# A change to a kernel

A Trainium2 kernel in raw Bass. Each change is traced through the code before it is run; then its result is given, and at the end why.

## The inputs

From the reference program:

~~~python
D_MODEL = 1024
BATCH = 1
SEQ = 256
DEPTH = 2
MLA_HEADS = 4
MLA_NOPE = 128
MLA_ROPE = 64
MLA_V = 128
MLA_Q_RANK = 384
MLA_KV_RANK = 256
ROPE_THETA = 10000.0
DIFF_HEADS = 4
DIFF_QK = 64
DIFF_V = 2 * DIFF_QK
MIX_WIDTH = MLA_HEADS * MLA_V + DIFF_HEADS * DIFF_V
IN_SIZES = (MLA_Q_RANK, MLA_KV_RANK, MLA_ROPE,
            DIFF_HEADS * 2 * DIFF_QK, DIFF_HEADS * 2 * DIFF_QK, DIFF_HEADS * DIFF_V)
IN_COLS = MLA_Q_RANK + MLA_KV_RANK + MLA_ROPE + 3 * DIFF_HEADS * 2 * DIFF_QK
NUM_BUCKETS = 32
MAX_DISTANCE = 128
D_FF_DENSE = 2816
N_EXPERTS = 8
TOP_K = 2
D_FF_EXPERT = 3584
N_DENSE = (DEPTH + 1) // 2
N_MOE = DEPTH // 2
DN_ALPHA = (2 * DEPTH) ** 0.25
DN_BETA = (8 * DEPTH) ** -0.25
BLOCK_Q = 128
PLE_DIM = 256
N_EVEN = (DEPTH + 1) // 2
N_ODD = DEPTH // 2
RG_WIDTH = 512
RG_BLOCKS = 8
RG_BLOCK = RG_WIDTH // RG_BLOCKS
RG_CONV = 4
RG_C = 8.0
ML_HEADS = 4
ML_HEAD_DIM = 128
ML_WIDTH = ML_HEADS * ML_HEAD_DIM
ML_CONV = 4
ML_CHUNK = 64
AT_HEADS = 16
def setup_inputs(seed=0):
    out = dict(first_inputs(seed))
    for name, value in second_inputs(seed + 1).items():
        if name != "x":
            out[name + "_2"] = value
    return out
def setup_inputs(seed=0):
    import zlib
    import numpy as np
    out = dict(_drawn_inputs(seed))
    spreads = {}
    factors = {'mla_q_norm': 8.0,
     'mla_kv_norm': 8.0,
     'diff_lambda': 2.745,
     'diff_norm': 6.262,
     'norm_ple_2': 5.795,
     'rg_b_a_2': 8.0,
     'rg_b_x_2': 8.0,
     'ml_conv_b_2': 7.6,
     'at_q_norm_2': 8.0,
     'at_k_norm_2': 8.0,
     'at_sinks_2': 52.279,
     'ff_conv_b_2': 4.494}
    for name, (base, spread) in spreads.items():
        noise = np.random.default_rng([zlib.crc32(name.encode()), seed]).standard_normal(out[name].shape)
        drawn = base * np.exp(spread * noise) if base else spread * noise
        out[name] = __import__('jax').numpy.asarray(drawn.astype(out[name].dtype))
    for name, factor in factors.items():
        out[name] = (out[name] * factor).astype(out[name].dtype)
    return out
~~~

## The kernel

This version passes the check below. Parts that the changes do not touch are left out, as marked.

~~~python
import math
from contextlib import ExitStack
import numpy as np
import concourse.bass as bass
from concourse import mybir
ALU = mybir.AluOpType
ACT = mybir.ActivationFunctionType
F = mybir.dt.float32
I32 = mybir.dt.int32
FR = mybir.dt.float32r
AX = mybir.AxisListType.X
P = 128
STOP = 99
CAP = 128
# ... lines 15 to 30 left out
def offsets(table):
    at, out = 0, {}
# ... lines 33 to 36 left out
def const_array():
# ... lines 38 to 63 left out
    pos = np.arange(256, dtype=np.float32)
# ... lines 65 to 72 left out
    oh = np.zeros((32, 384))
    oh[bucket, 255 - n] = 1
    put("oh", oh)
    s4 = np.zeros((4, 4, P))
    for h in range(4):
        s4[h, h] = 1
# ... lines 79 to 83 left out
class Prog:
# ... lines 85 to 91 left out
    def sem(self, name):
        s = self.ctx.enter_context(self.nc.semaphore(name))
        self.count[s] = 0
        return s
    def fresh(self, tag):
        self.own = {e: self.sem(f"done_{e}{tag}") for e in "TVAG"}
    def wait(self, e, after):
        for t in after:
# ... lines 100 to 105 left out
            if self.known[e].get(s, 0) < v:
                self.known[e][s] = v
                self.q[e].append(("wait", s, v))
    def op(self, e, fn, args, after, kw=None, inc=True):
# ... lines 110 to 116 left out
    def dma(self, e, s, out, in_, after=()):
        self.wait(e, after)
        eng = {"S": self.nc.sync, "A": self.nc.scalar, "G": self.nc.gpsimd}[e]
        self.q[e].append(("op", eng.dma_start, (out, in_), {}, s, 16))
        self.count[s] += 16
        return (s, self.count[s])
# ... lines 123 to 148 left out
    def flush(self):
# ... lines 150 to 153 left out
        def _(e):
            self.run("T", self.q["T"])
        @block.vector
        def _(e):
            self.run("V", self.q["V"])
        @block.scalar
        def _(e):
            self.run("A", self.q["A"])
        @block.gpsimd
        def _(e):
            self.run("G", self.q["G"])
        @block.sync
        def _(e):
            self.run("S", self.q["S"])
def build(nc, d, out):
    plan = []
# ... lines 170 to 172 left out
    with ExitStack() as ctx:
        pr = Prog(nc, ctx)
        program(nc, ctx, pr, d, out, plan, [])
        pr.flush()
def program(nc, ctx, pr, d, out, plan, listed):
    def sb(name, shape, dt=F):
        return ctx.enter_context(nc.sbuf_tensor(name, shape, dt))
    V, A, G, T = nc.vector, nc.scalar, nc.gpsimd, nc.tensor
# ... lines 181 to 186 left out
    def mm(o, lhsT, rhs, start, stop, *after, inc=False, **kw):
        kw = dict(kw, start=start, stop=stop)
        return pr.op("T", T.matmul, (o, lhsT, rhs), after, kw, inc=inc)
    def act(o, i, func, *after, **kw):
        return pr.op("A", A.activation, (o, i, func), after, kw)
    def tt(o, x, y, op, *after):
        return v(V.tensor_tensor, (o, x, y, op), *after)
    def ts(o, x, s1, s2, op0, op1, *after):
        if op1 is None:
            return v(V.tensor_scalar, (o, x, s1, None, op0), *after)
        return v(V.tensor_scalar, (o, x, s1, s2, op0, op1), *after)
    def stt(o, x, s, y, op0, op1, *after):
        return v(V.scalar_tensor_tensor, (o, x, s, y, op0, op1), *after)
    def vcopy(o, i, *after):
        return v(V.tensor_copy, (o, i), *after)
    def acopy(o, i, *after):
        return act(o, i, ACT.Copy, *after)
    MUL, ADD, SUB, MAX, MIN = ALU.mult, ALU.add, ALU.subtract, ALU.max, ALU.min
# ... lines 205 to 208 left out
    X = sb("X", [P, 2, 1024])
    XT = sb("XT", [P, 8, 256])
# ... lines 211 to 214 left out
    XH = sb("xh", [P, 8, 256], FR)
    XL = sb("xl", [P, 8, 256], FR)
    YH = sb("yh", [P, 5, 256], FR)
    YL = sb("yl", [P, 5, 256], FR)
    Tz = sb("Tz", [P, 4, 256])
    CS = sb("CS", [P, 2, 256])
    SC = sb("SC", [P, 1024])
    AR = sb("arena", [P, AREA])
    PSM = ctx.enter_context(nc.psum_tensor("psum", [P, 8, 512], F))
    def C(name):
        o, n = coff[name]
        return CT[:, o:o + n]
    def S(name):
        o, n = soff[name]
        return SM[:, o:o + n]
    ident, ones = C("ident"), C("ones")[:, 0:128]
    class Area:
        at = 0
    def take(*shape):
        n = int(np.prod(shape))
        o = Area.at
        Area.at += n
        assert Area.at <= AREA, Area.at
        w = AR[:, o:o + n]
        if len(shape) == 2:
            return w.rearrange("p (a b) -> p a b", a=shape[0])
        if len(shape) == 3:
            return w.rearrange("p (a b c) -> p a b c", a=shape[0], b=shape[1])
        return w
# ... lines 244 to 246 left out
    def pair(fixed=None, hold=False):
        while fixed is None and turn[0] % 4 in held:
            turn[0] += 1
        i = turn[0] % 4 if fixed is None else fixed
        if fixed is None:
            turn[0] += 1
        if hold:
            held.add(i)
        return i, PSM[:, 2 * i:2 * i + 2, :].rearrange("p a b -> p (a b)"), free[2 * i] + free[2 * i + 1]
    def freed(i, *tokens):
        held.discard(i)
        free[2 * i] = list(tokens)
        free[2 * i + 1] = list(tokens)
    lanes = [[], []]
    def pump():
        for lane in lanes:
            while lane:
                try:
                    next(lane[0])
                    break
                except StopIteration:
                    lane.pop(0)
    def drain():
        while lanes[0] or lanes[1]:
            pump()
    raws = [(RAW[:, i, :], pr.sem(f"w{i}")) for i in range(NS)]
    ring = {"raws": list(raws), "raw": [[] for _ in range(NS)], "free": [[] for _ in range(NU)], "m": 0, "n": 0, "out": 0,
            "busy": [False] * NS, "used": 0, "fetched": 0, "ready": [], "half": None}
    def split(hi, lo, x, after, flo=()):
        th = act(hi, x, ACT.Copy, *after)
        tl = tt(lo, x, hi.bitcast(F), SUB, th, *flo)
        return th, tl
    def halves(v3, by):
        _, a, b = v3.shape
# ... lines 281 to 286 left out
    def fetch():
        src, shape, by = plan[ring["fetched"]]
        q = ring["m"] % len(ring["raws"])
        raw, sem = ring["raws"][q]
        ring["busy"][q] = True
        raw = raw[:, 0:shape[0] * shape[1]].rearrange("p (a b) -> p a b", a=shape[0])
        if by == "whole":
            t = pr.dma("S", sem, raw, src, ring["raw"][q])
# ... lines 295 to 299 left out
        if h == 0:
            ring["half"] = pr.dma("S", sem, raw, src, ring["raw"][q])
# ... lines 302 to 305 left out
        th, tl = split(hi, lo, halves(raw, by)[h], [ring["half"], ring["free"][s]])
# ... lines 307 to 313 left out
    def ahead():
        while (ring["out"] < NU and ring["fetched"] < len(plan) and plan[ring["fetched"]] is not None
               and (ring["half"] is not None or not ring["busy"][ring["m"] % len(ring["raws"])])):
            fetch()
    def load(src, shape, by="cols"):
        listed.append((src, shape, by))
        if plan is None:
            if by == "whole":
                return [(0, RAW[:, 0, 0:shape[0] * shape[1]].rearrange("p (a b) -> p a b", a=shape[0]), None)]
            return [(0, (unit_view(WH, 0, shape, by), unit_view(WL, 0, shape, by)), None) for _ in range(2)]
        ahead()
        n = 1 if by == "whole" else 2
        while len(ring["ready"]) < n:
            fetch()
        ring["used"] += 1
        return [ring["ready"].pop(0) for _ in range(n)]
    def more_raws(views):
        for i, v0 in enumerate(views):
            ring["raws"].append((v0, extra_sems[i]))
# ... lines 333 to 341 left out
    extra_sems = [pr.sem(f"v{i}") for i in range(4)]
    def boundary():
        listed.append(None)
        if plan is not None:
            assert plan[ring["fetched"]] is None and not ring["ready"]
            ring["used"] += 1
            ring["fetched"] += 1
    def release(s, *tokens):
        if plan is None:
            return
        if isinstance(s, tuple):
            ring["raw"][s[1]] = list(tokens)
            ring["busy"][s[1]] = False
            return
        ring["free"][s] = list(tokens)
        ring["out"] -= 1
    def cols(w, c0, n):
        return w[:, c0:c0 + n].rearrange("(k p) n -> p k n", p=P)
# ... lines 360 to 368 stand in the diff
    tP = pr.dma("A", s_p, POS[:, :], d["positions"].partition_broadcast(P))
# ... lines 370 to 377 stand in the diff
    def rsqrt(dst, val, w, *after):
        x1, hv = w
        t = ts(x1.bitcast(I32), val.bitcast(I32), 1, None, ALU.logical_shift_right, None, *after)
        t = ts(dst.bitcast(I32), x1.bitcast(I32), -1.0, float(0x5F3759DF), MUL, ADD, t)
        t2 = ts(hv, val, -0.5, None, MUL, None, *after)
        for _ in range(3):
            t = tt(x1, dst, dst, MUL, t)
            t = tt(x1, x1, hv, MUL, t, t2)
            t = stt(dst, x1, 1.5, dst, ADD, MUL, t)
        return t
    def log1p_neg_exp(dst, x, w, *after):
# ... lines 389 to 401 left out
    def row_scales(groups, inv_n, eps, heads, *after, at=256):
        w = len(groups) * heads
        i, ps, fr = pair()
# ... lines 405 to 412 left out
        tk = None
# ... lines 414 to 421 left out
        tk = rsqrt(r, val, (w1, w2), tk)
        return r.rearrange("p (t n) -> p t n", t=2), tk
    def spread(ps, r, n, heads, *after, inc=True):
        tk = None
        for t in range(2):
            m = P // heads
            for h in range(heads):
                c = heads * n + h
                tk = mm(ps[h * m:(h + 1) * m, t * P:(t + 1) * P], r[:, t, c:c + 1].to_broadcast([P, m]), ident,
                        True, True, *after, inc=inc and t == 1 and h == heads - 1)
        return tk
    def gemm_a(ps, w, c0, x, kn, *after, inc=True):
        tk = None
        for k in range(kn):
            wh, wl = w[0][:, k, c0:c0 + P], w[1][:, k, c0:c0 + P]
            mm(ps, wh, x[0][:, k, :], k == 0, False, *after, XW[k] if x is XX else None)
            mm(ps, wh, x[1][:, k, :], False, False)
            tk = mm(ps, wl, x[0][:, k, :], False, k == kn - 1, inc=inc and k == kn - 1)
        return tk
# ... lines 441 to 443 left out
        return mm(ps, x[1], w[0], False, last, inc=inc)
    def gemm_b2(ps2, srcs, n, x, k0s, *after):
        tk = None
        total = sum(k for _, k in srcs)
        kk = 0
        for src, kn in srcs:
            for s, w, t0 in load(src, (kn, n), "rows"):
                for k in range(kn // 2):
                    for t in range(2):
                        xs = tuple(h[:, k0s + kk, t * P:(t + 1) * P] for h in x)
                        tk = step_b(ps2[t], xs, (w[0][:, k, :], w[1][:, k, :]), kk == 0, kk == total - 1, t0, *after,
                                    XW[k0s + kk] if x is XX else None,
                                    inc=k == kn // 2 - 1 and t == 1)
                    kk += 1
                release(s, tk)
                pump()
        return tk
    def four_a(w, c0, x, *after):
        i, ps, fr = pair()
        tk = None
        for c in range(2):
            for n, (s, ww, t0) in enumerate(load(cols(w, c0 + c * 256, 256), (8, 256))):
                o = ps[:, (2 * c + n) * 256:(2 * c + n + 1) * 256]
                tk = gemm_a(o, ww, 0, x, 8, fr, t0, *after)
                release(s, tk)
        return i, ps, tk
    XX, YY = (XH, XL), (YH, YL)
    XW = [[] for _ in range(8)]
    def splits(src, k0, n, *after):
        o = []
        for k in range(k0, k0 + n, 2):
            th, tl = split(XH[:, k:k + 2, :], XL[:, k:k + 2, :], src[:, k:k + 2, :], after)
            XW[k] = XW[k + 1] = [th, tl]
            o += [th, tl]
        return o
    def to_xT(Z, tz, scale, bias, *after):
        outs = []
        for b in range(2):
            i, ps, fr = pair()
            tk = None
            for t in range(2):
                for k in range(4):
                    kk = 4 * b + k
# ... lines 487 to 490 left out
            for k in (0, 2, 1, 3):
                kk = 4 * b + k
                o, s = XT[:, kk, :], ps[:, k * 256:(k + 1) * 256]
                sc = scale[:, kk:kk + 1]
# ... lines 495 to 505 left out
    def layer_norm(banks, tb, gb, gT, bT, base, free_src):
# ... lines 507 to 509 left out
        Z = take(2, 1024)
# ... lines 511 to 523 left out
        else:
            Z = base
# ... lines 526 to 532 left out
        tXT = to_xT(Z, [z0, z1], gT, bT)
        y = []
        for t, z in ((0, z0), (1, z1)):
            u = g(G.tensor_tensor, (X[:, t, :], Z[:, t, :], LG[:, 0, :], MUL), z, gb)
            y.append(g(G.tensor_tensor, (X[:, t, :], X[:, t, :], LG[:, 1, :], ADD), u))
        return y, tXT
    def rms_in(tx, gT, *after):
        Z = take(2, 1024)
        va, rs, w1, w2 = (SC[:, o:o + 2] for o in (42, 44, 46, 48))
        ss = SC[:, 50:54].rearrange("p (t h) -> p t h", t=2)
        tk = []
        for t in range(2):
            for h in range(2):
                c = slice(h * 512, (h + 1) * 512)
                tk.append(act(Z[:, t, c], X[:, t, c], ACT.Square, tx[(2 * t + h) if len(tx) == 4 else t], *after,
                              accum_out=ss[:, t, h:h + 1]))
        x = tt(va, ss[:, :, 0], ss[:, :, 1], ADD, *tk)
        x = ts(va, va, 1.0 / 1024, 1e-6, MUL, ADD, x)
        x = rsqrt(rs, va, (w1, w2), x)
# ... lines 552 to 560 stand in the diff
        s_t = pr.sem("tz")
        y = pr.dma("S", s_t, d["scratch"], R4[0:4, :], [x])
        base = d["scratch"]
        y = pr.dma("S", s_t, TB, bass.AP(tensor=base.tensor, offset=base.offset, ap=[[1, P], [384, 4], [1, 256]]), [y])
        i, ps, fr = pair()
        for n in range(2):
            tk = mm(ps[:, n * 512:(n + 1) * 512], C("anti"), TB[:, 2 * n:2 * n + 2, :].rearrange("p a b -> p (a b)"),
                    True, True, fr, y, inc=n == 1)
        x = tt(Tz[:, :, :], ps.rearrange("p (h j) -> p h j", h=4), C("maskM").unsqueeze(1).to_broadcast([P, 4, 256]),
               ADD, tk)
        freed(i, x)
        return x
    def trig():
        pf, an, kk, rr = (take(256) for _ in range(4))
        x = vcopy(pf, POS[:, :], tP)
        x = ts(an, pf, C("invf"), None, MUL, None, x, tC)
        for n in range(2):
            y = ts(kk, an, 1.0 / (2 * math.pi), 0.25 if n == 0 else 0.0, MUL, ADD, x)
            y = ts(kk, kk, 12582912.0, -12582912.0, ADD, ADD, y)
            y = stt(rr, kk, -6.28125, an, MUL, ADD, y)
            y = stt(rr, kk, -0.0019340515136718750, rr, MUL, ADD, y)
            y = stt(rr, kk, -(2 * math.pi - 6.28125 - 0.0019340515136718750), rr, MUL, ADD, y)
            if n == 0:
                y = ts(rr, rr, math.pi / 2, None, ADD, None, y)
            y = ts(rr, rr, 3.1415925, -3.1415925, MIN, MAX, y)
            x = act(CS[:, n, :], rr, ACT.Sin, y)
        return x
    def soft(u, L, bias_ap, scale, tlog, psidx, ps, W, sink=None):
        base = 64 + 16 * (u % 8)
        nm, sm = SC[:, base:base + 4], SC[:, base + 4:base + 8]
        if sink is None:
            x = stt(L, ps, scale, bias_ap, MUL, ADD, tlog)
        else:
            for b in range(2):
                x = stt(L[:, 2 * b:2 * b + 2, :], ps[:, b], scale, bias_ap, MUL, ADD, tlog)
        freed(psidx, x)
        x = v(V.tensor_reduce, (nm, L, AX, MAX), x, negate=True)
        if sink is not None:
            x = tt(nm, nm, sink[0], MIN, x)
            sk = SC[:, base + 8:base + 12]
            y = tt(sk, nm, sink[1], ADD, x)
        tk = []
# ... lines 603 to 612 left out
        tk = None
# ... lines 614 to 619 left out
    def pT(u, parts, t, PT, W, *after):
        i, ps, fr = pair()
        tk = None
        nb = W // P
        for h in range(4):
            for kb in range(nb):
                o = ps[:, (h * nb + kb) * P:(h * nb + kb + 1) * P]
                for n, (L, D, tl) in enumerate(parts):
                    tk = mm(o, L[:, h, kb * P:(kb + 1) * P], D[:, h, :], n == 0, n == len(parts) - 1, fr, tl,
                            inc=(h == 3 and kb == nb - 1 and n == len(parts) - 1))
        src = ps[:, 0:4 * W].rearrange("p (h x) -> p h x", h=4)
        if W == P:
            x = [vcopy(PT[:, :, 0:W], src, tk, *after)]
        else:
            x = [vcopy(PT[:, 0:2, 0:W], src[:, 0:2, :], tk, *after), acopy(PT[:, 2:4, 0:W], src[:, 2:4, :], tk, *after)]
# ... lines 635 to 642 stand in the diff
        flat = "p a b -> p (a b)"
        QT, QR, KT, DQ, DK = take(4, 256), take(4, 256), take(4, 256), take(4, 256), take(4, 256)
        KR = take(256)
        VM, DV = take(2, 512), take(2, 512)
        CC = take(5, 256)
        MT = XT
        Ls = [take(4, 256) for _ in range(3)]
        SQ = AR[:, Area.at - 2048:Area.at - 768].rearrange("p (a b) -> p a b", a=5)
        SQ2 = Ls[0]
        Ds = [take(4, 128) for _ in range(3)]
        PTs = [take(4, 256)]
        lam = SC[:, 200:212]
# ... lines 655 to 661 stand in the diff
        i1, p1, k1 = four_a(w, 512, XX)
        iL, pL, fL = pair()
        kL = mm(pL[:, 0:2], C("ones")[0:64, 0:128], lam[0:64, 0:2], True, True, fL, x, inc=True)
        c1 = vcopy(CC[:, 4, :], p1[:, 0:256], k1)
        q1 = act(SQ[:, 4, :], CC[:, 4, :], ACT.Square, c1)
        KC = Ls[0][:, 0, :]
        ckr = tt(KC, p1[:, 256:512], C("cos1"), MUL, k1)
        cdq = acopy(DQ[:, 0:2, :].rearrange(flat), p1[:, 512:1024], k1)
        freed(i1, c1, ckr, cdq)
        x = act(lam[:, 2:4], pL[:, 0:2], ACT.Exp, kL)
        freed(iL, x)
        x = tt(lam[:, 4:5], lam[:, 3:4], lam[:, 2:3], SUB, x)
        tlam = ts(lam[:, 4:5], lam[:, 4:5], -lam0, None, ADD, None, x)
# ... lines 675 to 703 stand in the diff
            for m, (s5, w5, t5) in enumerate(load(cols(d[f"w_uq{l}"], n * 512, 512), (3, 512))):
                for c in range(2):
                    o = ps[:, (2 * m + c) * 256:(2 * m + c + 1) * 256]
                    tk = gemm_a(o, w5, c * P, YY, 3, fr, t5, tn, inc=c == 1)
                release(s5, tk)
            pp.append((i, ps, tk))
        (i6, p6, k6), (i7, p7, k7) = pp
        cq = acopy(QT.rearrange(flat), p6, k6)
        freed(i6, cq)
        cr = tt(QR, p7.rearrange("p (a b) -> p a b", a=4), C("cos1").unsqueeze(1).to_broadcast([P, 4, 256]), MUL, k7)
        freed(i7, cr)
        (s6, w6, t6), (s7, w7, t7) = load(cols(d[f"w_ukv{l}"], 0, 1024), (2, 1024))
        CK = (YH[:, 3:5, :], YL[:, 3:5, :])
        i8, p8, f8 = pair()
# ... lines 718 to 730 left out
        def logits_mla(u, t, L, D):
            W = P * (t + 1)
            i, ps, fr = pair()
            tk = None
            for h in range(4):
                o = ps[:, h * W:(h + 1) * W]
                mm(o, QT[:, h, t * P:(t + 1) * P], KT[:, h, 0:W], True, False, fr, cq, ck)
                tk = mm(o, QR[:, h, t * P:(t + 1) * P], KR[:, 0:W], False, True, cr, ckr, inc=h == 3)
            m = C("maskM")[:, 256 - W:256].unsqueeze(1).to_broadcast([P, 4, W])
            r, z = soft(u, L[:, :, 0:W], m, (192) ** -0.5, tk, i, ps[:, 0:4 * W].rearrange("p (h x) -> p h x", h=4), W)
            return [(L, D, diags(D, r, None, z))], W, t, 0
        def logits_diff(u, t, c, L, D):
            W = P * (t + 1)
            i, ps, fr = pair()
            tk = None
            for h in range(4):
                o = ps[:, h * W:(h + 1) * W]
                tk = mm(o, DQ[64 * c:64 * c + 64, h, t * P:(t + 1) * P], DK[64 * c:64 * c + 64, h, 0:W], True, True,
                        fr, cdq, x2, y2, x5, inc=h == 3)
            r, z = soft(u, L[:, :, 0:W], Tz[:, :, 256 - W:256], 0.125, tk, i,
                        ps[:, 0:4 * W].rearrange("p (h x) -> p h x", h=4), W)
            return L, D, diags(D, r, None if c == 0 else nlam, z, tlam)
        mt = {}
        def finish(u):
            parts, W, t, base = u
            PT = PTs[0]
            x = pT(0, parts, t, PT, W, state.get("pt"))
            i, ps, fr = pair()
            tk = None
            VV = VM if base == 0 else DV
            for h in range(4):
                for kb in range(W // P):
                    tk = mm(ps[:, h * P:(h + 1) * P], VV[:, kb, h * P:(h + 1) * P], PT[:, h, kb * P:(kb + 1) * P],
                            kb == 0, kb == W // P - 1, fr, x, cv, cdv, inc=(h == 3 and kb == W // P - 1))
            state["pt"] = tk
# ... lines 766 to 798 stand in the diff
        tks = {}
        for g0 in range(0, kn, 2):
            units = load(rows(w, g0, 2), (2, 1024), "rows")
            last = g0 == kn - 2
            if g0 == kn // 2:
                drain()
            order = ([(k, t, h) for t in range(2) for h in range(2) for k in range(2)] if last else
                     [(k, t, h) for k in range(2) for t in range(2) for h in range(2)])
            for k, t, h in order:
                s, ww, t0 = units[k]
                kk = g0 + k
                tks[(t, h)] = step_b(pp[t][1][:, h * 512:(h + 1) * 512], tuple(q[:, kk, t * P:(t + 1) * P] for q in x),
                                     tuple(q[:, 0, h * 512:(h + 1) * 512] for q in ww), kk == 0, kk == kn - 1, t0, fr,
                                     XW[kk] if x is XX else None, inc=k == 1 if last else (t == 1 and h == 1))
# ... lines 813 to 819 left out
    def ffn(wg, wu, wd, nf, hidden):
# ... lines 821 to 823 left out
        def down(j, hT, th):
            last = 2 * j == nf - 2
            units = load(rows(wd, 2 * j, 2), (2, 1024), "rows")
# ... lines 827 to 841 left out
        for j in range(nf // 2):
            i = 2 + j % 2
            _, ps, fr = pair(i)
# ... lines 845 to 856 left out
    def swiglu_hidden(HT, TH):
        def f(j, ps, tk, i):
# ... lines 859 to 865 left out
            th, tl = split(hh, hl, h, [z, hfree[k]])
            return (hh, hl), [th, tl]
        return f
    def conv_hidden(l, HT, TH, CV):
        fw, fb = S(f"fcw{l}").rearrange("p (j c) -> p j c", j=3), S(f"fcb{l}")
        def f(j, ps, tk, i):
# ... lines 872 to 889 left out
            th, tl = split(hh, hl, h, [z, hfree[k]])
# ... lines 891 to 897 left out
    def moe(xr, tXT, tLG):
        Area.at = 0
        NP = 256 // CAP
        ACC = take(2, 1024)
        XE = [take(8, CAP) for _ in range(2)]
        SE = [take(2, CAP) for _ in range(2)]
        SW = [take(2, CAP) for _ in range(2)]
        GT = [take(256) for _ in range(2)]
        YE = take(1024)
        HT = [take(2 * CAP) for _ in range(2)]
        TH = [take(2 * CAP) for _ in range(2)]
        L, pos, msk, gate, rank, s2 = (SC[:, 512 + 16 * n:528 + 16 * n] for n in range(6))
        T8 = SC[:, 608:624]
        gt = SC[:, 640:768]
        eq = SC[:, 768:896]
        sm = SC[:, 896:920]
        FL = sb("flag", [P, 8], I32)
        i, ps, fr = pair(2)
        for t in range(2):
            for k in range(8):
                tk = mm(ps[:, t * 8:(t + 1) * 8], XT[:, k, t * P:(t + 1) * P], S("router")[:, k * 8:(k + 1) * 8],
                        k == 0, k == 7, fr, tXT, inc=(t == 1 and k == 7))
        trouter = tk
        x = vcopy(L, ps[:, 0:16], tk)
# ... lines 922 to 949 left out
        i, ps, fr = pair(2)
# ... lines 951 to 954 left out
        tk = mm(ps[:, 16:24], ones, msk[:, 8:16], False, True, inc=True)
# ... lines 956 to 964 left out
        def one_pass(p):
# ... lines 966 to 975 left out
            def prepare(e):
# ... lines 977 to 990 left out
                src = ps[:, 0:8 * CAP].rearrange("p (k c) -> p k c", k=8)
# ... lines 992 to 1010 left out
            for e in range(8):
# ... lines 1012 to 1024 left out
                for j in range(14):
                    k = n % 2
                    ps = PSM[:, k, :]
                    for m, wn in enumerate(("moe_g", "moe_u")):
                        (s, ww, t0), = load(cols(d[wn][e], j * 256, 256), (8, 256), "whole")
                        for c in range(2):
                            for q in range(8):
                                tk = mm(ps[:, (2 * m + c) * CAP:(2 * m + c + 1) * CAP], ww[:, q, c * P:(c + 1) * P],
                                        XE[b][:, q, :], q == 0, q == 7, t0, free[k], txe[b], inc=c == 1 and q == 7)
                        release(s, tk)
                    gp, up = ps[:, 0:2 * CAP], ps[:, 2 * CAP:4 * CAP]
                    x = act(TH[k], gp, ACT.Tanh, tk, scale=0.5)
                    y = stt(TH[k], TH[k], 1.0, gp, ADD, MUL, x)
                    z = stt(HT[k], TH[k], 0.5, up, MUL, MUL, y)
                    free[k] = [z]
                    hh, hl = YHf[:, k * 256:(k + 1) * 256], YLf[:, k * 256:(k + 1) * 256]
                    pend.append((j, k, (hh, hl), list(split(hh, hl, HT[k], [z, st["h"][k]]))))
                    if len(pend) > 1:
                        tq = down(*pend.pop(0))
                    n += 1
                    if j == 3 and e > 0:
                        scatter(e - 1)
                    if j == 5 and e < 7:
                        select(e + 1)
                    if j == 8 and e < 7:
                        prepare(e + 1)
                tq = down(*pend.pop(0))
                st["xe"][b] = tk
                y1 = vcopy(YE[0:CAP, 0:512], PSM[0:CAP, 2, :], tq, st["yread"])
                y2 = acopy(YE[0:CAP, 512:1024], PSM[0:CAP, 3, :], tq, st["yread"])
                st["ye"] = [y1, y2]
                free[2] = [y1]
                free[3] = [y2]
# ... lines 1058 to 1061 left out
        for p in range(1, NP):
            pr.wait_all(tfl)
            boundary()
            saved = (dict(ring, raw=list(ring["raw"]), free=list(ring["free"]), raws=list(ring["raws"]), busy=list(ring["busy"])), [list(x) for x in free], dict(tacc))
            pr.branch(FL[0:1, p:p + 1], f"_{p}")
            ring["raws"] = [(v0, pr.sem(f"w{i}_{p}")) for i, (v0, _) in enumerate(ring["raws"])]
            one_pass(p)
            pr.join()
            boundary()
            old, fr, ta = saved
            ring.update(old, used=ring["used"], fetched=ring["fetched"])
            for i in range(8):
                free[i] = fr[i]
            tacc.update(ta)
        if NX:
            fewer_raws()
        return layer_norm(None, lambda t, h: tacc[t], tLG, S("g21"), S("b21"), ACC, None)
    def conv(dst, src, w, c, b, *after):
        x = ts(dst, src, w[:, 3, c:c + 1], b, MUL, ADD, *after)
        for s in range(1, 4):
            x = stt(dst[:, s:256], src[:, 0:256 - s], w[:, 3 - s, c:c + 1], dst[:, s:256], MUL, ADD, x)
        return x
    def recurrence_params():
        nsp, w1, w2, w3 = (SC[:, 976 + 4 * n:980 + 4 * n] for n in range(4))
        x = log1p_neg_exp(nsp, S("lam"), (w1, w2, w3))
        x = ts(w1, S("lam"), -1.0, 0.0, MUL, MAX, x)
        x = tt(nsp, nsp, w1, ADD, x)
        tns = ts(nsp, nsp, -4.0, None, MUL, None, x)
        hba, hbx, hmn = SC[:, 992:996], SC[:, 996:1000], SC[:, 1000:1004]
        tha = ts(hba, S("rba"), 0.5, None, MUL, None)
        thx = ts(hbx, S("rbx"), 0.5, None, MUL, None)
        thm = ts(hmn, S("mnorm"), 0.5, None, MUL, None)
        return nsp, tns, hba, tha, hbx, thx, hmn, thm
    def hybrid(tXT, params):
        nsp, tns, hba, tha, hbx, thx, hmn, thm = params
        w = d["hy_w"]
        XR, GR, QK, VV, OO = take(4, 256), take(4, 256), take(8, 256), take(2, 512), take(4, 256)
        XC, QC, MT = take(4, 256), take(8, 256), XT
        TR, TI, AA = take(4, 256), take(4, 256), take(4, 256)
        L, PT, D = QK[:, 0:4, :], QK[:, 4:8, :], take(4, 128)
        ROW = take(6, 256)
        flat = "p a b -> p (a b)"
        bn = S("bin")
        K = {}
# ... lines 1106 to 1109 left out
        def proj(name, dst, n0, col):
# ... lines 1111 to 1117 left out
            for c in range(4):
                o, src, b = dst[:, c, :], ps[:, c * 256:(c + 1) * 256], bn[:, n0 + c:n0 + c + 1]
# ... lines 1120 to 1177 left out
        def unit(t, *names):
            yield from until("trow", "gc", "em", "q", "k", *names)
            W = P * (t + 1)
# ... lines 1181 to 1197 left out
            dn, nd = SC[:, o:o + 4], SC[:, o + 4:o + 8]
# ... lines 1199 to 1218 left out
        def merge():
# ... lines 1220 to 1224 left out
            sq = act(AA, MT[:, 4:8, :], ACT.Square, K["y0"], K["y1"], K["aa"])
            r, tr = row_scales([[AA[:, h, :]] for h in range(4)], 1.0 / 128, 1e-6, 1, sq)
# ... lines 1227 to 1234 left out
        def recurrence():
# ... lines 1236 to 1265 left out
            xt = act(TR.rearrange(flat), TR.rearrange(flat), ACT.Tanh, x)
# ... lines 1267 to 1272 left out
            for c in range(4):
                x2 = v(V.tensor_tensor_scan, (XR[:, c, :], AA[:, c, :], TI[:, c, :], 0.0, MUL, ADD), x)
# ... lines 1275 to 1285 left out
        i, ps, fr = pair()
# ... lines 1287 to 1295 left out
        i, ps, fr = pair(hold=True)
        tk = gemm_b2([ps[:, 0:512], ps[:, 512:1024]],
                     [(w[n * 512:(n + 1) * 512, 2048:2560].rearrange("(k p) n -> p k n", p=P), 4) for n in range(2)],
                     512, XX, 0, fr)
# ... lines 1300 to 1306 left out
    def window():
        w = d["at_w"]
        QB, SQ = take(12, 256), take(12, 256)
        VV, MT = take(2, 256), XT
        Ls = [take(4, 256) for _ in range(3)]
        Ds = [take(4, 128) for _ in range(3)]
        PTs = [take(4, 256) for _ in range(3)]
        flat = "p a b -> p (a b)"
        rc, rq, rr, tqk = {}, {}, {}, {}
# ... lines 1316 to 1321 left out
        def scales(n):
            rr[n] = row_scales([[SQ[:, 4 * n + c, :]] for c in range(4)], 1.0 / 64, 1e-6, 2, rq[n], at=256 + 64 * n)
        def norm(n):
            q4 = QB[:, 4 * n:4 * n + 4, :]
            i, ps, fr = pair()
            for c in range(4):
                tk = spread(ps[:, c * 256:(c + 1) * 256], rr[n][0], c, 2, fr, rr[n][1], inc=c == 3)
            gn = S("aqn") if n < 2 else S("akn")
            rc[n] = stt(q4, q4, gn, ps.rearrange("p (c x) -> p c x", c=4), MUL, MUL, tk, rc[n])
            freed(i, rc[n])
        def rope(n):
            q4, s4 = QB[:, 4 * n:4 * n + 4, :], SQ[:, 4 * n:4 * n + 4, :]
            i, ps, fr = pair()
            for c in range(2):
# ... lines 1336 to 1342 stand in the diff
        qk(2)
        qk(0)
        scales(2)
        i, ps, fr = pair()
        tk = gemm_b2([ps[:, 0:256], ps[:, 512:768]], [(cols(w, 1536, 256), 8)], 256, XX, 0, fr)
        tv = acopy(VV, ps.rearrange("p (t n) -> p t n", t=2)[:, :, 0:256], tk)
# ... lines 1349 to 1351 left out
        nsk = SC[:, 960:976]
        tsk = ts(nsk, S("sinks"), -1.0, None, MUL, None)
# ... lines 1354 to 1359 left out
        mt = []
        def start(u):
            gr, t = u // 2, u % 2
            W = P * (t + 1)
            L, D = Ls[u % 3], Ds[u % 3]
            i, ps, fr = pair()
            for j in range(4):
                h = 4 * gr + HEAD[j]
                o = 64 * (h % 2)
                c0 = (j // 2) * 512 + (j % 2) * W
                tk = mm(ps[:, c0:c0 + W], QB[o:o + 64, h // 2, t * P:(t + 1) * P], QB[o:o + 64, 8 + gr, 0:W],
                        True, True, fr, tqk[gr // 2], tqk[2], inc=j == 3)
            m = C("maskW")[:, 256 - W:256].unsqueeze(1).to_broadcast([P, 2, W])
            r, z = soft(u, L[:, :, 0:W], m, 0.125, tk, i,
                        ps.rearrange("p (b x) -> p b x", b=2)[:, :, 0:2 * W].rearrange("p b (h x) -> p b h x", h=2), W,
                        sink=(nsk[:, 4 * gr:4 * gr + 4], S("sinks")[:, 4 * gr:4 * gr + 4]))
            return [(L, D, diags(D, r, None, z))], W, t, gr, u
        def end(q):
# ... lines 1378 to 1380 left out
            i, ps, fr = pair()
            for j in range(4):
                h = HEAD[j]
                o = 64 * (h % 2)
                for kb in range(W // P):
                    tk = mm(ps[o:o + 64, (h // 2) * P:(h // 2 + 1) * P], VV[:, kb, gr * 64:(gr + 1) * 64],
                            PT[:, j, kb * P:(kb + 1) * P], kb == 0, kb == W // P - 1, fr, x, tv,
                            inc=(j == 3 and kb == W // P - 1))
            ptr[u % 3] = tk
            z = acopy(MT[:, 2 * gr:2 * gr + 2, t * P:(t + 1) * P], ps[:, 0:256].rearrange("p (h x) -> p h x", h=2), tk)
            freed(i, z)
# ... lines 1392 to 1411 stand in the diff
        pr.wait("S", [t])
    stage = 0
# ... lines 1414 to 1420 stand in the diff
            freed(idx[0], tags[0], tags[1])
            freed(idx[1], tags[2], tags[3])
        xr, tXT = layer_norm(lambda t, h: res[(t, h)][0], lambda t, h: [res[(t, h)][1], xr], tLG,
                             S(f"g1{l}"), S(f"b1{l}"), None, fsrc)
        state["xt"] = tXT
        stage += 1
        if STOP == stage:
            return finish_out(xr)
        tLG = load_ln(f"ln2_g{l}", f"ln2_b{l}", xr)
        for k in range(4):
            hfree[k] = None
# ... lines 1432 to 1437 stand in the diff
                                 add_alpha_free(y))
        else:
            xr, tXT = moe(xr, tXT, tLG)
        state["xt"] = tXT
        stage += 1
        if STOP == stage:
            return finish_out(xr)
    for l in range(2):
        Area.at = 0
        tXT = rms_in(xr, S(f"nm{l}"), tXT)
        Area.at = 0
        if l == 0:
            hybrid(tXT, params)
        else:
            window()
        res, idx = project(d[f"w_out{l}"], XX, 8)
        xr2 = []
        for t in range(2):
            for h in range(2):
                xs = X[:, t, h * 512:(h + 1) * 512]
                xr2.append(tt(xs, xs, res[(t, h)][0], ADD, res[(t, h)][1], xr))
# ... lines 1459 to 1464 left out
        Area.at = 0
        tXT = rms_in(xr, S(f"nf{l}"), tXT)
        state["xt"] = tXT
# ... lines 1468 to 1482 left out
        Area.at = 8192
        tXT = rms_in(xr, S(f"np{l}"), tXT)
        Area.at = 0
# ... lines 1486 to 1513 left out
def _layout(inp):
# ... lines 1515 to 1541 left out
    k4 = q[:, 1024:1280].reshape(1024, 4, 1, 64)
# ... lines 1543 to 1598 left out
~~~

## The check

Each version is built for the chip and then run in the instruction-level simulator with its race detector on. The run must end, and the outputs must be finite and agree with the reference within bounds. A version can fail by a data race, a semaphore race, a deadlock, NaN or inf, wrong values, a read of memory that it has not written, or a refusal by the build. The simulator fills memory that was never written with NaN and refuses most reads of bytes that still belong to an earlier tile.

## Change 1, to the kernel above

~~~diff
--- before.py
+++ after.py
@@ -360,9 +360,9 @@
     def rows(w, r0, n):
         return w[r0 * P:(r0 + n) * P, :].rearrange("(k p) n -> p k n", p=P)
     s_c, s_x, s_ln, s_o = pr.sem("c"), pr.sem("x"), pr.sem("ln"), pr.sem("o")
+    tX0 = pr.dma("A", pr.sem("xt"), XT[:, :, :], d["xT"].rearrange("(k p) n -> p k n", p=P))
     pr.dma("A", s_c, CT[:, :], d["consts"])
     tC = pr.dma("A", s_c, SM[:, :], d["smalls"])
-    pr.dma("A", s_x, XT[:, :, :], d["xT"].rearrange("(k p) n -> p k n", p=P))
     tX = pr.dma("A", s_x, X[:, :, :], d["x"].rearrange("(t p) n -> p t n", p=P))
     POS = sb("pos", [P, 256], I32)
     s_p = pr.sem("p")
@@ -370,8 +370,6 @@
     BV = sb("bv", [P, 512])
     tBV = pr.dma("A", s_p, BV[:, :], d["b_v"].partition_broadcast(P))
     tP = tBV
-    if plan is not None:
-        ahead()
     def load_ln(gn, bn, after):
         pr.dma("A", s_ln, LG[:, 0, :], d[gn].partition_broadcast(P), after)
         return pr.dma("A", s_ln, LG[:, 1, :], d[bn].partition_broadcast(P), after)
@@ -552,9 +550,8 @@
         z0 = ts(Z[:, 0, :], X[:, 0, :], rs[:, 0:1], None, MUL, None, x)
         z1 = act(Z[:, 1, :], X[:, 1, :], ACT.Copy, x, scale=rs[:, 1:2])
         return to_xT(Z, [z0, z1], gT, None)
-    def bias_table():
+    def bias_table(R4, TB):
         i, ps, fr = pair()
-        R4, TB = take(384), take(4, 256)
         tk = mm(ps[0:4, 0:384], S("relb")[0:32, :], C("oh")[0:32, :], True, True, tC, inc=True)
         x = vcopy(R4[0:4, :], ps[0:4, 0:384], tk)
         freed(i, x)
@@ -635,8 +632,8 @@
         freed(i, *x)
         return x
     state = {}
-    params = None
-    def mixer1(l, extra):
+    params, tTrig = None, None
+    def mixer1(l):
         Area.at = 0
         lam0 = 0.8 - 0.6 * math.exp(-0.3 * l)
         w = d[f"w_in{l}"]
@@ -655,7 +652,7 @@
         dl = S(f"dl{l}")
         x = tt(lam[0:64, 0:1], dl[0:64, 0:1], dl[0:64, 1:2], MUL, tC)
         x = tt(lam[0:64, 1:2], dl[0:64, 2:3], dl[0:64, 3:4], MUL, x)
-        i0, p0, k0 = four_a(w, 0, XX, extra)
+        i0, p0, k0 = four_a(w, 0, XX)
         c0 = vcopy(CC[:, 0:4, :].rearrange(flat), p0, k0)
         q0 = act(SQ[:, 0:4, :], CC[:, 0:4, :], ACT.Square, c0)
         freed(i0, c0)
@@ -675,29 +672,31 @@
         nlam = lam[:, 4:5]
         r, tr = row_scales([[SQ[:, c, :] for c in range(3)], [SQ[:, c, :] for c in (3, 4)]],
                            [1.0 / 384, 1.0 / 256], [1e-6, 1e-6], 1, q0, q1)
-        i2, p2, k2 = four_a(w, 1024, XX)
-        x2 = acopy(DQ[:, 2:4, :].rearrange(flat), p2[:, 0:512], k2)
-        y2 = vcopy(DK[:, 0:2, :].rearrange(flat), p2[:, 512:1024], k2)
-        freed(i2, x2, y2)
-        i4, p4, f4 = pair()
-        spread(p4[:, 0:256], r, 0, 1, f4, tr, inc=False)
-        k4 = spread(p4[:, 256:512], r, 1, 1, tr)
-        kf = mm(p4[:, 512:768], C("fold"), KC, True, True, ckr, inc=True)
-        tn = []
-        for c in range(5):
-            sc = S(f"qn{l}")[:, c:c + 1] if c < 3 else S(f"kvn{l}")[:, c - 3:c - 2]
-            rb = p4[:, 0:256] if c < 3 else p4[:, 256:512]
-            tn.append(stt(CC[:, c, :], CC[:, c, :], sc, rb, MUL, MUL, k4, c0, c1, q0, q1))
-        ckr = vcopy(KR, p4[:, 512:768], kf)
-        freed(i4, tn[-1], ckr)
-        th, tl = split(YH[:, :, :], YL[:, :, :], CC, tn)
-        tn = [th, tl]
-        i5, p5, f5 = pair()
-        for n, (s4, w4, t4) in enumerate(load(cols(w, 1536, 256), (8, 256))):
-            k5 = gemm_a(p5[:, n * 256:(n + 1) * 256], w4, 0, XX, 8, f5, t4)
-            release(s4, k5)
-        x5 = acopy(DK[:, 2:4, :].rearrange(flat), p5[:, 0:512], k5)
-        freed(i5, x5)
+        N = {}
+        def latent_norm():
+            yield
+            i4, p4, f4 = pair()
+            spread(p4[:, 0:256], r, 0, 1, f4, tr, inc=False)
+            k4 = spread(p4[:, 256:512], r, 1, 1, tr)
+            kf = mm(p4[:, 512:768], C("fold"), KC, True, True, ckr, inc=True)
+            tn = []
+            for c in range(5):
+                sc = S(f"qn{l}")[:, c:c + 1] if c < 3 else S(f"kvn{l}")[:, c - 3:c - 2]
+                rb = p4[:, 0:256] if c < 3 else p4[:, 256:512]
+                tn.append(stt(CC[:, c, :], CC[:, c, :], sc, rb, MUL, MUL, k4, c0, c1, q0, q1))
+            ckr2 = vcopy(KR, p4[:, 512:768], kf)
+            freed(i4, tn[-1], ckr2)
+            th, tl = split(YH[:, :, :], YL[:, :, :], CC, tn)
+            N.update(tn=[th, tl], ckr=ckr2)
+        lanes[0].append(latent_norm())
+        i3, p3, f3 = pair(hold=True)
+        k3 = gemm_b2([p3[:, 0:512], p3[:, 512:1024]],
+                     [(w[n * 512:(n + 1) * 512, 1792:2304].rearrange("(k p) n -> p k n", p=P), 4) for n in range(2)],
+                     512, XX, 0, f3)
+        cdv = acopy(DV.rearrange(flat), p3, k3)
+        freed(i3, cdv)
+        drain()
+        tn, ckr = N["tn"], N["ckr"]
         pp = []
         for n in range(2):
             i, ps, fr = pair()
@@ -766,33 +765,58 @@
             z = acopy(MT[:, base:base + 4, t * P:(t + 1) * P], ps[:, 0:512].rearrange("p (h x) -> p h x", h=4), tk)
             freed(i, z)
             mt[(base, t)] = z
-        u0 = logits_mla(0, 0, Ls[0], Ds[0])
-        u1 = logits_mla(1, 1, Ls[1], Ds[1])
-        i3, p3, f3 = pair(hold=True)
-        k3 = gemm_b2([p3[:, 0:512], p3[:, 512:1024]],
-                     [(w[n * 512:(n + 1) * 512, 1792:2304].rearrange("(k p) n -> p k n", p=P), 4) for n in range(2)],
-                     512, XX, 0, f3)
-        cdv = acopy(DV.rearrange(flat), p3, k3)
-        freed(i3, cdv)
-        finish(u0)
+        def latent():
+            u0 = logits_mla(0, 0, Ls[0], Ds[0])
+            yield
+            u1 = logits_mla(1, 1, Ls[1], Ds[1])
+            yield
+            yield
+            finish(u0)
+            yield
+            finish(u1)
+        lanes[0].append(latent())
+        if l == 0:
+            bias_table(Ls[2].rearrange(flat)[:, 0:384], CC[:, 0:4, :])
+        i2, p2, f2 = pair(hold=True)
+        for c in range(2):
+            for n, (s4, w4, t4) in enumerate(load(cols(w, 1024 + 256 * c, 256), (8, 256))):
+                k2 = gemm_a(p2[:, (2 * c + n) * 256:(2 * c + n + 1) * 256], w4, 0, XX, 8, f2, t4)
+                release(s4, k2)
+                pump()
+        x2 = acopy(DQ[:, 2:4, :].rearrange(flat), p2[:, 0:512], k2)
+        y2 = vcopy(DK[:, 0:2, :].rearrange(flat), p2[:, 512:1024], k2)
+        freed(i2, x2, y2)
+        i5, p5, f5 = pair(hold=True)
+        for n, (s4, w4, t4) in enumerate(load(cols(w, 1536, 256), (8, 256))):
+            k5 = gemm_a(p5[:, n * 256:(n + 1) * 256], w4, 0, XX, 8, f5, t4)
+            release(s4, k5)
+            pump()
+        x5 = acopy(DK[:, 2:4, :].rearrange(flat), p5[:, 0:512], k5)
+        freed(i5, x5)
+        drain()
+        def tail():
+            finish((d0, P, 0, 4))
+            d1.append(logits_diff(5, 1, 1, Ls[2], Ds[2]))
+            sq = [act(SQ2[:, :, 0:P], MT[:, 4:8, 0:P], ACT.Square, mt[(4, 0)])]
+            yield
+            yield
+            finish((d1, 256, 1, 4))
+            sq.append(act(SQ2[:, :, P:256], MT[:, 4:8, P:256], ACT.Square, mt[(4, 1)]))
+            yield
+            r, tr = row_scales([[SQ2[:, h, :]] for h in range(4)], 1.0 / 128, 1e-5, 1, sq)
+            yield
+            i, ps, fr = pair()
+            for h in range(4):
+                tk = spread(ps[:, h * 256:(h + 1) * 256], r, h, 1, fr, tr, inc=h == 3)
+            dn = SC[:, 220:221]
+            x = ts(dn, S(f"dn{l}"), 1.0 - lam0, None, MUL, None)
+            x = stt(MT[:, 4:8, :], MT[:, 4:8, :], dn, ps.rearrange("p (h x) -> p h x", h=4), MUL, MUL, tk, x, sq)
+            freed(i, x)
+            splits(XT, 4, 4, x)
         d0 = [logits_diff(2, 0, 0, Ls[2], Ds[2]), logits_diff(3, 0, 1, Ls[0], Ds[0])]
-        finish(u1)
         d1 = [logits_diff(4, 1, 0, Ls[1], Ds[1])]
-        finish((d0, P, 0, 4))
-        d1.append(logits_diff(5, 1, 1, Ls[2], Ds[2]))
-        splits(XT, 0, 4, mt[(0, 0)], mt[(0, 1)])
-        sq = [act(SQ2[:, :, 0:P], MT[:, 4:8, 0:P], ACT.Square, mt[(4, 0)])]
-        finish((d1, 256, 1, 4))
-        sq.append(act(SQ2[:, :, P:256], MT[:, 4:8, P:256], ACT.Square, mt[(4, 1)]))
-        r, tr = row_scales([[SQ2[:, h, :]] for h in range(4)], 1.0 / 128, 1e-5, 1, sq)
-        i, ps, fr = pair()
-        for h in range(4):
-            tk = spread(ps[:, h * 256:(h + 1) * 256], r, h, 1, fr, tr, inc=h == 3)
-        dn = SC[:, 220:221]
-        x = ts(dn, S(f"dn{l}"), 1.0 - lam0, None, MUL, None)
-        x = stt(MT[:, 4:8, :], MT[:, 4:8, :], dn, ps.rearrange("p (h x) -> p h x", h=4), MUL, MUL, tk, x, sq)
-        freed(i, x)
-        splits(XT, 4, 4, x)
+        splits(XT, 0, 4, mt[(0, 0)], mt[(0, 1)], k5)
+        lanes[0].append(tail())
     def project(w, x, kn):
         pp = [pair(hold=True), pair(hold=True)]
         fr = [p[2] for p in pp]
@@ -1336,7 +1360,7 @@
                 tk = mm(ps[:, c * 512:(c + 1) * 512], C("rot"), q4[:, 2 * c:2 * c + 2, :].rearrange(flat), True, True,
                         fr, rc[n], inc=c == 1)
             y = tt(s4, ps.rearrange("p (c x) -> p c x", c=4), CS[:, 1, :].unsqueeze(1).to_broadcast([P, 4, 256]), MUL, tk,
-                   rr[n][1])
+                   rr[n][1], tTrig)
             freed(i, y)
             z = tt(q4, q4, CS[:, 0, :].unsqueeze(1).to_broadcast([P, 4, 256]), MUL, rc[n], tk)
             tqk[n] = tt(q4, q4, s4, ADD, y, z)
@@ -1392,20 +1416,26 @@
             mt.append(z)
         units = [start(0), start(1)]
         norm(1)
-        for u in range(2, 8):
+        for u in range(2, 6):
             if u == 3:
                 rope(1)
             units.append(start(u))
             end(units[u - 2])
-            if u == 5:
-                splits(XT, 0, 4, mt[0:4])
-        end(units[6])
-        end(units[7])
-        splits(XT, 4, 4, mt[4:8])
-    Area.at = 0
-    tTz = bias_table()
-    tTrig = trig()
-    tXT = splits(XT, 0, 8, tX)
+        splits(XT, 0, 4, mt[0:4])
+        def tail():
+            for u in (6, 7):
+                units.append(start(u))
+                end(units[u - 2])
+                yield
+            end(units[6])
+            yield
+            end(units[7])
+            splits(XT, 4, 4, mt[4:8])
+        lanes[0].append(tail())
+    tXT = splits(XT, 0, 4, tX0)
+    if plan is not None:
+        fetch()
+    tXT += splits(XT, 4, 4, tX0)
     xr = [tX]
     def finish_out(toks):
         t = pr.dma("S", s_o, out.rearrange("(t p) n -> p t n", p=P), X[:, :, :], toks)
@@ -1414,7 +1444,7 @@
     for l in range(2):
         tLG = load_ln(f"ln1_g{l}", f"ln1_b{l}", xr)
         state["pt"] = None
-        mixer1(l, [tTz, tTrig])
+        mixer1(l)
         res, idx = project(d[f"w_o{l}"], XX, 8)
         Area.at = 0
         def fsrc(tags):
@@ -1432,6 +1462,7 @@
         if l == 0:
             HT, TH = take(2, 512), take(2, 512)
             params = recurrence_params()
+            tTrig = trig()
             y, ty = ffn(d["ffn_g"], d["ffn_u"], d["ffn_d"], 22, swiglu_hidden(HT, TH))
             Area.at = 2048 + 2048
             xr, tXT = layer_norm(lambda t, h: y[2 * t + h], lambda t, h: [ty[2 * t + h], xr], tLG, S("g20"), S("b20"), None,
~~~

### Trace

1. The hunks in order.
   - Setup: the `XT` load goes first, on its own semaphore "xt" (`tX0`). The `s_x` semaphore now carries only `X`. The early `ahead()` is gone.
   - `bias_table(R4, TB)` gets its buffers from the caller.
   - `mixer1(l)` loses `extra`, and `four_a(w, 0, XX)` loses the table waits.
   - `latent_norm` becomes a lane beside the DV `gemm_b2` (w columns 1792 to 2304).
   - `latent()` becomes a lane beside the DQ/DK projections. In layer 0, `bias_table` runs in mid-mixer on `Ls[2]` and `CC[:, 0:4]`. `tail()` goes into a lane for `project`.
   - `rope` gains `tTrig`. The end of `window` becomes a lane. The start splits XT in two parts with a `fetch()` between. `trig()` moves behind `recurrence_params()`.

2. Setup semaphores. `tX0` is ("xt", 16), with one DMA on that semaphore. `tX` is now (s_x, 16), with one DMA before its wait. Both initial splits wait for `tX0`, so no read of XT relies on `tX`. `fetch()` stands under `plan is not None`, and later `load` calls `ahead()` again. This closes.

3. First use of constants. With `extra` gone, does T read constants before they land? The first `gemm_a` calls read only XH/XL and weights. `kL` waits for `x`, a V product that waited for `tC`, and it precedes `row_scales` on T. `ckr` reads `cos1` on V after V's own `tC` wait. Closed.

4. `latent_norm` names. It reads `ckr` from the enclosing function and assigns only `ckr2`. The outer `ckr` changes only after `drain()`. `r, tr` are not reassigned in `mixer1`, because `tail` has its own. `N` is filled before `N["tn"]`, since `drain()` stands between. `gemm_b2` has two loads of two units, hence four pumps. The generator's only yield comes before its `pair()`, so no unheld pair stays open across a yield. `i3` is held. Closed.

5. SBUF of `bias_table`. `SQ` ends 256 floats into `Ls[2]`, so R4 overlaps `SQ[:, 4]`. The row-sum matmuls read it, and V waited on them when forming `r`, before the R4 copy on V. `CC[:, 0:4]` is read last by `split(YH, YL, CC, tn)`, whose V half waits for its A half and precedes the R4 copy on V. The scratch DMA waits for that copy `x`, and the TB DMA waits for the scratch DMA. V's count therefore covers the CC reads. Closed.

6. PSUM of `bias_table`. Its first lines are `i, ps, fr = pair()` and `tk = mm(ps[0:4, 0:384], S("relb")[0:32, :], C("oh")[0:32, :], True, True, tC, inc=True)`. The wait list holds `tC` and not `fr`. Formerly this was the first `pair()` of the program, with no earlier reader. Which pair does it take now?
   - `i0` = 0, `i1` = 1, `iL` = 2, `row_scales` = 3, `i3` = 0 (held, then freed), `i4` = 1, `i6` = 2, `i7` = 3, `i8` = 0.
   - Part of the K/V work is left out. K is `KT` (4 x 256) and V is `VM` (2 x 512), each 1024 fp32, one full pair. K fills `i8`, so V takes the next, pair 1.
   - `latent()` is only appended and not pumped. `bias_table` then takes pair 2, banks 4 and 5.

7. Who used pair 2 last? `cq = acopy(QT.rearrange(flat), p6, k6)` on ScalarE, recorded by `freed(i6, cq)`. The new matmul writes bank 4, partitions 0 to 3, columns 0 to 383, all of which `cq` reads. Does T wait for `cq` by another way?
   - The logits matmuls name `cq`, but they sit in `latent()`, first pumped after `bias_table`.
   - `i8` waits for `cdv`, earlier on ScalarE than `cq`. Pair 1 waits for `tn[-1]` and `ckr2`, both before `cq`.
   - `tC` is a DMA token.

8. A weight token could cover it: if the ScalarE half of a `w_ukv` unit is issued after `cq`, then T's wait for it also covers `cq`. With four or more unit slots, the `load` of `w_uq` for n = 1 finds the first two released, and `ahead()` has split both `w_ukv` units by the end of that `load` at the latest, before `cq` is queued. The `load` after `cr` then fetches units that T needs only in the `i2` projection, after `bias_table`. `NU` is in a left-out line. With two or three slots the token would cover it, so this stays the uncertain link.

9. If nothing orders them, PE writes bank 4 while ScalarE may read it. The Trainium skill's PSUM page states that a TensorE write and a ScalarE read on one bank and quadrant at once collide, and its rule is to semaphore-guard PSUM by bank and quadrant. The PE work in between makes a real overlap unlikely in time, but it is no wait.

10. The second pair of `bias_table` is 3. Its matmuls name `fr` (`cr`), and they name `y` for TB. Tz is read in `soft` on V: `logits_diff` waits for `y2`, a V op later than the Tz write, so `tlog` carries the order. `d0` writes `Ls[2]` long after the scratch DMA was awaited through `y`. Closed.

11. Lane `latent`. `i2` and `i5` are held while pumps run. Each logits and `finish` chunk frees its pairs before it yields. `cdv` exists before `finish`. `drain()` precedes `d0`. Closed.

12. Lane `tail` and `project`. `splits(XT, 0, 4, ..., k5)` waits for the last T reader of XH. `project` reads chunks 0 to 3 at g0 = 0 and 2, and drains at g0 = 4 before using chunks 4 to 7. The two accumulator pairs are held, leaving two for the lane. `splits(XT, 4, 4, x)` follows the spread matmuls, which come after `k5` on T. Closed.

13. `window`. After u = 5, `end` has run for units 0 to 3, so `mt[0:4]` holds four tokens. The lane does 4 and 5, then 6 and 7, and the same drain protects chunks 4 to 7. `tTrig` is set in layer 0 before the call and reaches the CS read on `SQ`'s product; the cosine product on V follows it. Closed.

14. `trig` in the ffn part takes 1024 floats behind HT and TH. There `take` keeps it disjoint from HT and TH. `tP` covers POS. No finding.

15. Ranking. The one fault found is the first matmul of `bias_table`, which ignores `fr` now that pair 2 has a previous ScalarE reader. It depends on hidden weight-slot counts for accidental cover. The other moved accesses close. The forecast is a PSUM data race between that matmul and the `cq` copy.

Verdict before the run: it fails with a data race (chance of passing: 27 in 100).

### Result

The version failed with a data race.

~~~text
PsumBankConflict: PSUM bank conflict (core 0): PE WRITE(psum) and the earlier Activation READ(psum) both use PSUM bank 4, partitions 0-31, and nothing orders them: the earlier instruction is Activation instruction #39 and engine PE is only synchronized with Activation instructions through #36.
Prior Instruction I-24808 : ACT Activation out=[dt.float32@arena_set:[[14336, 128], [1, 1024]]] in=[dt.float32@psum_set+2048:[[4096, 128], [1, 1024]], 0, 1, 0] func=ActivationFunctionType.Copy  update:S[done_A]++1
Current Instruction I-459 :  PE Matmult wait:S[c]>=32 out=[dt.float32@psum_set+2048:[[4096, 4], [1, 384]]] in=[dt.float32@consts_set+1922:[[2883, 32], [1, 384]], dt.float32@smalls_set+1084:[[1088, 32], [1, 4]]] start_tensor_calc=True stop_tensor_calc=True tile_size=(32, 32) tile_position=(0, 0)  update:S[done_T]++1
~~~

## Trying a fix

Steps 6 to 8 found this: the PE write I-459 is the `relb` matmul of `bias_table`, on bank 4 of pair 2, waiting only for `c` at 32. Activation #39 is the `cq` copy; PE knows Activation through #36. The matmul must wait for `fr`, as the second one already does.

~~~diff
--- before.py
+++ after.py
@@ -553,5 +553,5 @@
     def bias_table(R4, TB):
         i, ps, fr = pair()
-        tk = mm(ps[0:4, 0:384], S("relb")[0:32, :], C("oh")[0:32, :], True, True, tC, inc=True)
+        tk = mm(ps[0:4, 0:384], S("relb")[0:32, :], C("oh")[0:32, :], True, True, fr, tC, inc=True)
         x = vcopy(R4[0:4, :], ps[0:4, 0:384], tk)
         freed(i, x)
~~~

`fr` holds the token that `freed(i6, cq)` stored, so the matmul starts only after the ScalarE copy has read pair 2. That copy depends on `k6`, an earlier matmul, so the wait closes no cycle. No semaphore count or memory total changes. The remaining risk is a second fault behind this one, in the lanes or the moved `trig`; the printed accesses there appear ordered, but parts are left out. Chance of passing: 85 in 100.

The patched version passed the check.

The pass confirms that `fr` on the `relb` matmul orders the write to pair 2 behind the `cq` copy, and the check showed no second fault behind it; the patched version was not run on a chip. The patch cures the fault: it gives up only the unordered start of that one matmul, and every moved lane of the change stays. In the printed code no other place needs the same repair.

## Why change 1 failed

The rule is that the first write to a rotating PSUM pair must be ordered after the pair's earlier readers; in this kernel the release tokens that `pair()` returns carry that order. The Trainium skill's PSUM page says a TensorE write and a ScalarE read of one bank and quadrant at once raise `PSUM_COLLISION`, so a chip is exposed too. Before the change, this was the program's first `pair()`, with no earlier reader.

The trace in hindsight. The forecast of the trace was right, and by the real cause. Steps 6 and 7 decided it, and they hold: the missing `fr`, pair 2 and `cq` as the unawaited reader.

Step 6 inferred pair 2 across left-out K/V lines, and the message's bank 4 confirms it. Step 8 left open whether a weight-split token covers `cq`, since `NU` is not printed. The message settles that no such cover exists, while the step's account of the slots stays unconfirmed. The failing run stopped before the accesses of steps 10 to 14; the patched version ran through the whole check and no fault showed there.

To carry over. When a helper that takes a rotating PSUM pair is moved from the start of a program to the middle, check that its first write to the pair is ordered after the pair's earlier readers, by the release tokens that `pair()` returns or by another wait that covers them. An unused `fr` is harmless only while the pair has no earlier reader or such a wait exists.
